# A change to a kernel

A Trainium2 kernel in Tile for eight cores. Each change is traced through the code before it is run; then its result is given, and at the end why.

## The inputs

From the reference program:

~~~python
D_MODEL = 1024
BATCH = 1
SEQ = 2048
DEPTH = 1
N_META = 16
MIX_WIDTH = 2 * D_MODEL
DN_HEAD_DIM = 128
DN_WIDTH = D_MODEL
DN_HEADS = DN_WIDTH // DN_HEAD_DIM
DN_CONV = 4
CHUNK = 64
SC_WIDTH = MIX_WIDTH - DN_WIDTH
SC_CONV = 3
EPS = 1e-6
SPLITS = (
    3 * DN_WIDTH,
    4 * DN_WIDTH,
    4 * DN_WIDTH + DN_HEADS,
    4 * DN_WIDTH + 2 * DN_HEADS,
    4 * DN_WIDTH + 2 * DN_HEADS + SC_WIDTH,
    4 * DN_WIDTH + 2 * DN_HEADS + 2 * SC_WIDTH,
    4 * DN_WIDTH + 2 * DN_HEADS + 3 * SC_WIDTH,
)
IN_COLS = 4 * DN_WIDTH + 2 * DN_HEADS + 4 * SC_WIDTH
kernel_name = "hymba_gdn_shortconv_hybrid"
_drawn_inputs = setup_float32
def setup_float32(seed: int = 0) -> dict:
    key = jax.random.key(0)
    ks = jax.random.split(key, 12)
    x = jax.random.normal(ks[0], (BATCH, SEQ, D_MODEL), jnp.float32)
    meta_tokens = jax.random.normal(ks[1], (N_META, D_MODEL), jnp.float32)
    norm_g = 1.0 + 0.02 * jax.random.normal(ks[2], (DEPTH, D_MODEL), jnp.float32)
    w_in = jax.random.normal(ks[3], (DEPTH, D_MODEL, IN_COLS), jnp.float32) * (D_MODEL ** -0.5)
    dn_conv_w = jax.random.normal(ks[4], (DEPTH, DN_CONV, 3 * DN_WIDTH), jnp.float32) * (DN_CONV ** -0.5)
    dn_A_log = jnp.log(jax.random.uniform(ks[5], (DEPTH, DN_HEADS), jnp.float32, 1.0, 16.0))
    dt = jnp.exp(jax.random.uniform(ks[6], (DEPTH, DN_HEADS), jnp.float32, np.log(1e-3), np.log(1e-1)))
    dn_dt_bias = dt + jnp.log(-jnp.expm1(-dt))
    dn_out_g = 1.0 + 0.02 * jax.random.normal(ks[7], (DEPTH, DN_HEAD_DIM), jnp.float32)
    sc_conv_w = jax.random.normal(ks[8], (DEPTH, SC_CONV, SC_WIDTH), jnp.float32) * (SC_CONV ** -0.5)
    w_out = jax.random.normal(ks[9], (DEPTH, MIX_WIDTH, D_MODEL), jnp.float32) * (MIX_WIDTH ** -0.5)
    final_g = 1.0 + 0.02 * jax.random.normal(ks[10], (D_MODEL,), jnp.float32)
    return {"x": x, "meta_tokens": meta_tokens, "norm_g": norm_g, "w_in": w_in,
            "dn_conv_w": dn_conv_w, "dn_A_log": dn_A_log, "dn_dt_bias": dn_dt_bias,
            "dn_out_g": dn_out_g, "sc_conv_w": sc_conv_w, "w_out": w_out, "final_g": final_g}
def setup_float32(seed=0):
    import zlib
    import numpy as np
    out = dict(_drawn_inputs(seed))
    spreads = {}
    factors = {'meta_tokens': 3.271, 'norm_g': 2.956, 'dn_out_g': 7.781, 'final_g': 2.921}
    for name, (base, spread) in spreads.items():
        noise = np.random.default_rng([zlib.crc32(name.encode()), seed]).standard_normal(out[name].shape)
        drawn = base * np.exp(spread * noise) if base else spread * noise
        out[name] = __import__('jax').numpy.asarray(drawn.astype(out[name].dtype))
    for name, factor in factors.items():
        out[name] = (out[name] * factor).astype(out[name].dtype)
    return out
def setup_inputs():
    return {k: jnp.asarray(v).astype(jnp.bfloat16) for k, v in setup_float32(0).items()}
~~~

## The kernel

This version passes the check below.

~~~python
import numpy as np
import ml_dtypes
import concourse.bass as bass
from concourse import mybir
from concourse.libnrt import PhysicalAddress, physical_to_logical_core_id
from concourse.replica_groups import get_dma_mask_from_physical
BF = mybir.dt.bfloat16
F32 = mybir.dt.float32
ALU = mybir.AluOpType
ACTF = mybir.ActivationFunctionType
GROUP = [list(range(8))]
D = 1024
NM = 16
NT = 17
POS = NT * 128
EPS = 1e-6
LEVELS = (2, 4, 8, 16, 32, 64)
NEG = -1e30
def input_shard_spec():
    return {}
def _consts():
    i = np.arange(128)
    ident = np.eye(128, dtype=np.float32)
    cum = (i[:, None] <= i[None, :]).astype(np.float32)
    strict = np.where(i[None, :] > i[:, None], 0.0, NEG).astype(np.float32)
    incl = np.where(i[None, :] >= i[:, None], 0.0, NEG).astype(np.float32)
    m1t = ((i[None, :] == i[:, None] + 1) & (i[:, None] % 2 == 0)).astype(np.float32)
    lev = []
    for b in LEVELS[:-1]:
        kb, ib = i[:, None] // b, i[None, :] // b
        lev.append(((kb + 1 == ib) & (kb % 2 == 0)).astype(np.float32))
    bf = np.concatenate([ident, strict, incl, m1t] + lev, axis=1)
    return bf.astype(ml_dtypes.bfloat16), cum
class Sched:
    def __init__(self):
        self.t = 0.0
        self.eng = {"A": 0.0, "D": 0.0, "P": 0.0, "X": 0.0}
        self.ev = {}
        self.chains = []
    def add(self, prio, gen):
        self.chains.append([prio, 0.0, None, gen])
    def run(self):
        while self.chains:
            ok = []
            for c in self.chains:
                if c[2] is not None and c[2] in self.ev:
                    c[1] = max(c[1], self.ev[c[2]])
                    c[2] = None
                if c[2] is None:
                    ok.append(c)
            rdy = [c for c in ok if c[1] <= self.t]
            if rdy:
                c = min(rdy, key=lambda c: c[0])
            else:
                c = min(ok, key=lambda c: c[1])
                self.t = max(self.t, c[1])
            try:
                r = next(c[3])
            except StopIteration:
                self.chains = [d for d in self.chains if d is not c]
                continue
            if r[0] == "wait":
                c[2] = r[1]
            elif r[0] == "sig":
                self.ev[r[1]] = max(self.t, c[1])
            elif r[0] == "bg":
                now = max(self.t, c[1])
                for e, d in r[2]:
                    now = max(now + 0.12, self.eng[e]) + d
                    self.eng[e] = now
                self.ev[r[1]] = now + 0.1
            else:
                self.t += r[0]
                now = self.t
                for e, d in r[1]:
                    if e == "X":
                        now += d
                        continue
                    now = max(now + 0.12, self.eng[e]) + d
                    self.eng[e] = now
                c[1] = now + 0.1 if r[1] else self.t
                for e, d in (r[2] if len(r) > 2 else ()):
                    self.eng[e] = max(self.eng[e], self.t) + d
def kernel(tc, ins, outs):
    nc = tc.nc
    out = outs[0]
    V, S, P, T = nc.vector, nc.scalar, nc.gpsimd, nc.tensor
    x, w_in, w_out = ins["x"], ins["w_in"], ins["w_out"]
    pid = nc.partition_id()
    cbf, cf32 = _consts()
    cbf_d = nc.inline_tensor(cbf, name="cbf")
    cf32_d = nc.inline_tensor(cf32, name="cf32")
    def after(inst, dep):
        tc.add_manual_dep(inst.ins, dep.ins.name,
                          mybir.DependencyInfo(mybir.DependencyClass.Sync, mybir.DependencyReason.DATA), reason="order")
    with (
        tc.sbuf_pool(name="big", bufs=1) as big,
        tc.sbuf_pool(name="work", bufs=2) as work,
        tc.psum_pool(name="ps", bufs=1) as ps,
    ):
        xo = big.tile([128, 2, D], BF, name="xo")
        nc.sync.dma_start(out=xo[:, 0, :], in_=x[0, bass.ds(pid * 128, 128), :])
        C = big.tile([128, cbf.shape[1]], BF, name="C")
        nc.scalar.dma_start(out=C[:, 0:512], in_=cbf_d[:, 0:512])
        pr = big.tile([24, 128], BF, name="pr")
        nc.scalar.dma_start(out=pr[0:8, :], in_=ins["norm_g"][0].rearrange("(k p) -> k p", p=128))
        nc.sync.dma_start(out=xo[:, 1, :], in_=x[0, bass.ds(pid * 128 + 1024, 128), :])
        ident = C[:, 0:128]
        strict = C[:, 128:256]
        incl = C[:, 256:384]
        m1t = C[:, 384:512]
        levm = {b: C[:, 512 + 128 * n:640 + 128 * n] for n, b in enumerate(LEVELS[:-1])}
        xm = big.tile([NM, D], BF, name="xm", tag="mixc1")
        nc.scalar.dma_start(out=xm[:], in_=ins["meta_tokens"][:, :])
        wv = w_in[0].rearrange("(k p) c -> p k c", p=128)
        wqkv = big.tile([128, 3, 8, 128], BF, name="wqkv", tag="wqkv")
        wab = big.tile([128, 8, 16], BF, name="wab")
        for s in (2, 1, 0):
            if s == 0:
                nc.sync.dma_start(out=wab[:], in_=wv[:, :, 4096:4112])
            nc.sync.dma_start(out=wqkv[:, s], in_=wv[:, :, bass.ds(pid * 128 + s * 1024, 128)])
        cw = ins["dn_conv_w"]
        for j in range(4):
            nc.sync.dma_start(
                out=pr[8 + 3 * j:11 + 3 * j, :],
                in_=cw[0, j].rearrange("(s c) -> s c", s=3)[:, bass.ds(pid * 128, 128)],
            )
        nc.sync.dma_start(out=pr[20:23, :], in_=ins["sc_conv_w"][0, :, bass.ds(pid * 128, 128)])
        nc.sync.dma_start(out=pr[23:24, :], in_=ins["dn_out_g"][:, :])
        hd = big.tile([128, 2], BF, name="hd")
        nc.scalar.dma_start(out=hd[:, 0:1], in_=ins["dn_A_log"][0:1, bass.ds(pid, 1)].to_broadcast([128, 1]))
        nc.scalar.dma_start(out=hd[:, 1:2], in_=ins["dn_dt_bias"][0:1, bass.ds(pid, 1)].to_broadcast([128, 1]))
        onesf = big.tile([128, 128], F32, name="onesf")
        ones1 = big.tile([128, 1], BF, name="ones1")
        V.memset(ones1[:], 1.0)
        mhalf = big.tile([128, 4], F32, name="mhalf")
        V.memset(mhalf[:], -0.5)
        eb = big.tile([128, 1], F32, name="eb")
        V.memset(eb[:], EPS)
        hm = big.tile([128, 8, 128], BF, name="hm", tag="hm")
        V.memset(hm[:], 0.0)
        V.memset(onesf[:], 1.0)
        hmine = [big.tile([128, 8, 128], BF, name=f"hmine{i}", tag=f"hmine{i}") for i in range(2)]
        hx = [big.tile([128, 8, 8, 128], BF, name=f"hx{i}", tag=f"hx{i}") for i in range(2)]
        def rsq(a):
            p, n = a.shape
            P.tensor_scalar(a, a, EPS, None, ALU.add)
            P.tensor_tensor(a, a, mhalf[0:p, 0:n], ALU.pow)
        def stats(src, n):
            ss = work.tile([128, 1], F32, name="ss", bufs=3)
            xs = work.tile([128, D], BF, name="xs", tag="xs", bufs=3)
            S.activation(xs[:n], src, ACTF.Square, scale=1.0 / 32, accum_out=ss[:n])
            rsq(ss[:n])
            return xs, ss
        def scaled(src, n, st):
            xs, ss = st
            V.tensor_scalar(xs[:n], src, ss[:n], None, ALU.mult)
            return xs
        ms = tc.manual_schedule(engines={mybir.EngineType.PE, mybir.EngineType.DVE, mybir.EngineType.Pool, mybir.EngineType.Activation})
        ms.__enter__()
        BT = ("mm", "mm", "dA", "dA", "dB", "dB")
        bank_n = [0]
        def bank(shape, name):
            tag = BT[bank_n[0] % 6]
            bank_n[0] += 1
            return ps.tile(shape, F32, name=name, tag=tag, bufs=2)
        def transp(xs, n, k0, k1):
            pt = bank([128, 4, 128], "pt")
            for k in range(k0, k1):
                T.matmul(pt[:, k - k0, 0:n], lhsT=xs[:n, k * 128:(k + 1) * 128],
                         rhs=ident[0:n, 0:n], start=True, stop=True)
            return pt
        hdf = big.tile([128, 2], F32, name="hdf")
        na = big.tile([128, 1], F32, name="na")
        st0 = stats(xo[:, 0, :], 128)
        st1 = stats(xo[:, 1, :], 128)
        stm = stats(xm[:], NM)
        xs0 = scaled(xo[:, 0, :], 128, st0)
        pp = ps.tile([128, 24], F32, name="pp", tag="s", bufs=1)
        T.matmul(pp[:, 0:8], lhsT=pr[0:8, :], rhs=ident[0:8, 0:8], start=True, stop=True)
        gT = big.tile([128, 8], F32, name="gT")
        V.tensor_copy(gT[:], pp[:, 0:8])
        PIECES = ((0, 0, 2), (0, 2, 5), (0, 5, 8), (1, 0, 4), (1, 4, 8))
        abm = big.tile([128, 8, 3, 2], F32, name="abm")
        abr = big.tile([128, 8, 3, 2], F32, name="abr")
        sp = big.tile([128, 2, NT], F32, name="sp")
        def exchange(dst, src):
            with tc.collective(replica_groups=GROUP, shared_outs=[dst], sems=1) as cc:
                cc.remote_dma_broadcast_einops(dst, src, remote_sem=cc.sems[0], rearrange="R p S c -> S p R c")
                cc.wait_inc(cc.sems[0], 16, acquire=[dst])
        bc = []
        xss = {0: xs0}
        with tc.collective(replica_groups=GROUP, shared_outs=[hx[0][:], hx[1][:]], sems=len(PIECES)) as cc:
            for n, (i, k0, k1) in enumerate(PIECES):
                if i not in xss:
                    xss[i] = scaled(xo[:, i, :], 128, st1)
                pt = transp(xss[i], 128, k0, k1)
                V.tensor_tensor(hmine[i][:, k0:k1, :], pt[:, 0:k1 - k0, :],
                                gT[:, k0:k1].unsqueeze(2).to_broadcast([128, k1 - k0, 128]), ALU.mult)
                cc.remote_dma_broadcast_einops(
                    hx[i][:, :, k0:k1, :].rearrange("p r k t -> p r (k t)"),
                    hmine[i][:, k0:k1, :].rearrange("p k t -> p (k t)"),
                    remote_sem=cc.sems[n], repeat="R p c -> S p R c")
                bc.append(cc.last_trigger)
            for n, (i, k0, k1) in enumerate(PIECES):
                cc.wait_inc(cc.sems[n], 16, acquire=[hx[i][:, :, k0:k1, :]])
        prT = big.tile([128, 24], F32, name="prT")
        dog = prT[:, 23:24]
        xs = scaled(xm[:], NM, stm)
        pt = ps.tile([128, 8, NM], F32, name="ptm", tag="s", bufs=1)
        for k in range(8):
            T.matmul(pt[:, k, :], lhsT=xs[:NM, k * 128:(k + 1) * 128], rhs=ident[0:NM, 0:NM], start=True, stop=True)
        V.tensor_tensor(hm[:, :, 112:128], pt[:], gT[:].unsqueeze(2).to_broadcast([128, 8, NM]), ALU.mult)
        pab = ps.tile([128, 3, 16], F32, name="pab", tag="o", bufs=1)
        for i in range(3):
            for k in range(8):
                T.matmul(pab[:, i, :], lhsT=hmine[i][:, k, :] if i < 2 else hm[:, k, :], rhs=wab[:, k, :], start=(k == 0), stop=(k == 7))
        V.tensor_copy(abm[:].rearrange("p s i h -> p i h s"), pab[:].rearrange("p i (h s) -> p i h s", h=2))
        exchange(abr[:].rearrange("p r i h -> p r (i h)"), abm[:].rearrange("p s i h -> p s (i h)"))
        def params():
            pp = ps.tile([128, 24], F32, name="pp2", tag="s", bufs=1)
            T.matmul(pp[:], lhsT=pr[:], rhs=ident[0:24, 0:24], start=True, stop=True)
            V.tensor_copy(prT[:, 8:20], pp[:, 8:20])
            V.tensor_scalar(prT[:, 20:23], pp[:, 20:23], 0.5, None, ALU.mult)
            V.tensor_copy(prT[:, 23:24], pp[:, 23:24])
            V.tensor_copy(hdf[:], hd[:])
            S.activation(na[:], hdf[:, 0:1], ACTF.Exp)
            V.tensor_scalar(na[:], na[:], -1.0, None, ALU.mult)
        def late(o, i_, n=2):
            after(nc.sync.dma_start(out=o, in_=i_), bc[n])
        cum = big.tile([128, 128], F32, name="cum")
        late(cum[:], cf32_d[:, :])
        wz = big.tile([128, 8, 128], BF, name="wz")
        late(wz[:], wv[:, :, bass.ds(pid * 128 + 3072, 128)], 4)
        wsc = big.tile([128, 4, 8, 128], BF, name="wsc")
        for s in (1, 2, 0, 3):
            late(wsc[:, s], wv[:, :, bass.ds(pid * 128 + 4112 + s * 1024, 128)], 4)
        late(C[:, 512:], cbf_d[:, 512:], 4)
        wo = big.tile([128, 16, D], BF, name="wo")
        wov = w_out[0].rearrange("(k p) c -> p k c", p=128)
        for n in (2, 3, 0, 1):
            late(wo[:, 4 * n:4 * n + 4, :], wov[:, 4 * n:4 * n + 4, :], 4)
        fg = big.tile([128, D], BF, name="fg")
        late(fg[:], ins["final_g"][:].unsqueeze(0).to_broadcast([128, D]), 4)
        qk = big.tile([128, 2, POS], BF, name="qk")
        vT = big.tile([128, POS], BF, name="vT")
        P.memset(qk[:, :, 0:112], 0.0)
        P.memset(vT[:, 0:112], 0.0)
        pre = [big.tile([128, 3 + NM + 2048], BF, name=f"pre{s}", tag=f"pre{s}") for s in range(3)]
        for s in range(3):
            P.memset(pre[s][:, 0:3], 0.0)
        G = big.tile([128, 2, NT], F32, name="G")
        g = big.tile([128, NT], F32, name="g")
        def gates_g():
            for h, sc, bi in ((0, 1.0, hdf[:, 1:2]), (1, -1.0, 0.0)):
                S.activation(sp[:, h, 0:1], abr[:, 0, 2, h:h + 1], ACTF.Softplus, scale=sc, bias=bi)
                S.activation(sp[:, h, 1:17].rearrange("p (i r) -> p r i", i=2), abr[:, :, 0:2, h], ACTF.Softplus, scale=sc, bias=bi)
            V.tensor_scalar(g[:], sp[:, 0, :], na[:], None, ALU.mult)
        def gates_cum():
            pg = ps.tile([128, 2, NT], F32, name="pg", tag="s", bufs=1)
            T.matmul(pg[:, 0, :], lhsT=cum[:], rhs=g[:], start=True, stop=True)
            T.matmul(pg[:, 1, :], lhsT=onesf[:], rhs=g[:], start=True, stop=True)
            V.tensor_copy(G[:], pg[:])
        pss = ps.tile([128, 2, NT], F32, name="pss", tag="o", bufs=1)
        zs = big.tile([128, 2048], BF, name="zs")
        def rhs_of(wi, k):
            w = wi - 1
            return hx[w // 2][:, 4 * (w % 2):4 * (w % 2) + 4, k, :]
        def gproj(w, wi, dst_ps):
            for k in range(8):
                rhs = hm[:, k, 112:128] if wi == 0 else rhs_of(wi, k)
                T.matmul(dst_ps, lhsT=w[:, k, :], rhs=rhs, start=(k == 0), stop=(k == 7))
                if wi:
                    yield (0.263, ())
            if wi == 0:
                yield (0.2, ())
        def drain(gen):
            for _ in gen:
                pass
        def span(wi):
            return (0, NM) if wi == 0 else (NM + 512 * (wi - 1), 512)
        taps = lambda s: [prT[:, 8 + 3 * j + s:9 + 3 * j + s] for j in range(4)]
        lag = []
        def conv(wi, s, pm):
            t0, n = span(wi)
            S.copy(pre[s][:, 3 + t0:3 + t0 + n], pm[:, 0:n])
            cv = work.tile([128, 512], BF, name="cv", tag="cv", bufs=5)
            tp = taps(s)
            S.activation(cv[:, 0:n], pm[:, 0:n], ACTF.Copy, scale=tp[3])
            if wi:
                c0 = work.tile([128, 512], BF, name="c0", tag="cv", bufs=5)
                P.tensor_tensor(c0[:, 0:n], pre[s][:, t0:t0 + n], tp[0].to_broadcast([128, n]), ALU.mult)
            def tap(j):
                V.scalar_tensor_tensor(cv[:, 0:n], pre[s][:, t0 + j:t0 + j + n], tp[j], cv[:, 0:n], ALU.mult, ALU.add)
            def fin():
                if wi:
                    V.tensor_tensor(cv[:, 0:n], cv[:, 0:n], c0[:, 0:n], ALU.add)
                else:
                    tap(0)
                dst = (qk[:, s, :] if s < 2 else vT[:])[:, 112 + t0:112 + t0 + n]
                S.activation(dst, cv[:, 0:n], ACTF.Silu)
                if s == 0:
                    pend.append(squares(wi))
            lag.append([lambda: tap(2), lambda: tap(1), fin])
            step_conv()
        def step_conv():
            for one in list(lag):
                one.pop(0)()
                if not one:
                    lag.remove(one)
        def squares(wi):
            t0, n = span(wi)
            lo, hi = (0, 128) if wi == 0 else (112 + t0, 112 + t0 + n)
            sqk = work.tile([128, 2, 512], BF, name="sqk", tag="xs", bufs=3)
            V.tensor_tensor(sqk[:, :, 0:hi - lo], qk[:, :, lo:hi], qk[:, :, lo:hi], ALU.mult)
            return sqk, lo, hi
        def ssq(args):
            sqk, lo, hi = args
            for c in range(lo // 128, hi // 128):
                for s in range(2):
                    T.matmul(pss[:, s, c:c + 1], lhsT=sqk[:, s, c * 128 - lo:(c + 1) * 128 - lo], rhs=ones1[:],
                             start=True, stop=True)
        def z_window(wi):
            pz = bank([128, 512], "pz")
            drain(gproj(wz, wi, pz[:]))
            S.activation(zs[:, 512 * (wi - 1):512 * wi], pz[:], ACTF.Silu)
        pend = []
        pms = {}
        for n, (i, k0, k1) in enumerate(PIECES[:3]):
            if n == 2:
                params()
                pm0 = ps.tile([128, 3, 16], F32, name="pm0", tag="s", bufs=1)
                for s in (2, 1, 0):
                    drain(gproj(wqkv[:, s], 0, pm0[:, s, :]))
            for wi in (1, 2):
                for s in (2, 1, 0):
                    if k0 == 0:
                        pms[wi, s] = bank([128, 512], "pm")
                    for k in range(k0, k1):
                        T.matmul(pms[wi, s][:], lhsT=wqkv[:, s, k, :], rhs=rhs_of(wi, k), start=(k == 0), stop=(k == 7))
        gates_g()
        for s in (2, 1, 0):
            conv(0, s, pm0[:, s, :])
        for wi in (1, 2):
            for s in (2, 1, 0):
                conv(wi, s, pms[wi, s])
        for wi in (3, 4):
            for s in (2, 1, 0):
                pm = bank([128, 512], "pm")
                drain(gproj(wqkv[:, s], wi, pm[:]))
                conv(wi, s, pm)
            if wi == 4:
                step_conv()
                step_conv()
            z_window(2 * wi - 5)
            if wi == 3:
                for _ in range(2):
                    ssq(pend.pop(0))
                gates_cum()
            else:
                ssq(pend.pop(0))
                ssq(pend.pop(0))
            z_window(2 * wi - 4)
        mixc = [big.tile([128, 8, 128], BF, name=f"mixc{i}", tag=f"mixc{i}") for i in range(2)]
        mixall = big.tile([128, 3, 8, 128], BF, name="mixall", tag="wqkv")
        mixd = [mixall[:, 0], mixall[:, 1]]
        mixcr = [big.tile([128, 8, 128], BF, name=f"mixcr{i}", tag=f"hmine{i}") for i in range(2)]
        mixdr = [big.tile([128, 8, 128], BF, name="mixdr0", tag="hm")[:], mixall[:, 2]]
        fin = [nc.dram_tensor(f"fin{i}", [8, 128, D], BF) for i in range(2)]
        blk = tc.collective(replica_groups=GROUP, sems=6, shared_outs=[
            mixcr[0][:], mixcr[1][:], mixdr[0], mixdr[1], fin[0][:, :, :], fin[1][:, :, :]])
        cx = blk.__enter__()
        def exch(k, dst, src):
            inc = cx.remote_dma_broadcast_einops(dst, src, remote_sem=cx.sems[k], rearrange="R p S c -> S p R c")
            cx.wait_inc(cx.sems[k], inc, acquire=[dst])
        def gather(i, of):
            total = 0
            for arm in tc.SwitchCoreId([mybir.EngineType.Pool], n=256):
                chip = int(arm) % 128 // 8 * 8
                me = arm.logical % 8
                by_rank = {physical_to_logical_core_id(chip + k, arm.node_id_4) % 8: chip + k for k in range(8)}
                to = PhysicalAddress.from_phys(by_rank[0], node_id=arm.node_id_4)
                masks = [get_dma_mask_from_physical(by_rank[r], by_rank[0]) for r in range(8)]
                cx.remote_dma(fin[i][me], of, remote_sem=cx.sems[4 + i], pid=to.pnc, routing_id=to.rid,
                              dma_engine_mask=masks[me])
                if me == 0:
                    cx.wait_inc(cx.sems[4 + i], sum(bin(m).count("1") for m in masks), acquire=[fin[i][:, :, :]])
            with tc.If(pid == 0):
                nc.sync.dma_start(out=out[0, i * 1024:(i + 1) * 1024, :], in_=fin[i][:, :, :].rearrange("r p c -> (r p) c"))
        hf = [big.tile([128, D], F32, name=f"hf{i}", tag=f"pre{i + 1}") for i in range(2)]
        ch = big.tile([128, 2 + NM + 2048], BF, name="ch", tag="pre0")
        def fbank(name):
            return ps.tile([128, 512], F32, name=name, tag="mm", bufs=2)
        def mixc_at(wi):
            w = wi - 1
            return mixc[w // 2][:, 4 * (w % 2):4 * (w % 2) + 4, :].rearrange("p s t -> p (s t)")
        def sc_chain():
            P.memset(ch[:, 0:2], 0.0)
            for wi in range(5):
                t0, n = span(wi)
                pc = fbank("pc")
                yield from gproj(wsc[:, 1], wi, pc[:, 0:n])
                scc = work.tile([128, 512], BF, name="scc", tag="cv", bufs=5)
                S.copy(scc[:, 0:n], pc[:, 0:n])
                ph = fbank("ph")
                yield from gproj(wsc[:, 2], wi, ph[:, 0:n])
                V.tensor_tensor(ch[:, 2 + t0:2 + t0 + n], ph[:, 0:n], scc[:, 0:n], ALU.mult)
                if wi == 0:
                    continue
                y = work.tile([128, 512], BF, name="y", tag="cv", bufs=5)
                V.tensor_scalar(y[:], ch[:, t0:t0 + n], prT[:, 20:21], None, ALU.mult)
                for j in range(1, 3):
                    V.scalar_tensor_tensor(y[:], ch[:, t0 + j:t0 + j + n], prT[:, 20 + j:21 + j], y[:], ALU.mult, ALU.add)
                pb = fbank("pb")
                yield from gproj(wsc[:, 0], wi, pb[:])
                V.tensor_tensor(mixc_at(wi), pb[:], y[:], ALU.mult)
                yield (0, (), [("D", 3.0), ("A", 0.5)])
            yield ("sig", "schb")
            for wi in range(1, 5):
                pz = fbank("pzz")
                yield from gproj(wsc[:, 3], wi, pz[:])
                th = work.tile([128, 512], BF, name="th", bufs=1)
                S.activation(th[:], pz[:], ACTF.Tanh, scale=0.5)
                V.scalar_tensor_tensor(th[:], th[:], 1.0, pz[:], ALU.add, ALU.mult)
                P.tensor_tensor(mixc_at(wi), mixc_at(wi), th[:], ALU.mult)
                yield (0, (), [("D", 0.7), ("A", 0.5), ("P", 1.1)])
                if wi in (2, 4):
                    i = wi // 2 - 1
                    exch(i, mixcr[i][:], mixc[i][:])
                    if wi == 2:
                        yield ("sig", "mixcr0")
            for i in range(2):
                for q in range(2):
                    pw = yield from out_half(mixcr[i], 1, q)
                    V.tensor_tensor(hf[i][:, q * 512:(q + 1) * 512], pw[:], xo[:, i, q * 512:(q + 1) * 512], ALU.add)
                    yield (0, (), [("D", 0.6)])
                yield ("sig", f"osc{i}")
        def out_half(mr, s, q):
            pw = fbank("pw")
            for r in range(8):
                T.matmul(pw[:], lhsT=mr[:, r, :], rhs=wo[:, s * 8 + r, q * 512:(q + 1) * 512],
                         start=(r == 0), stop=(r == 7))
                yield (0.263, ())
            return pw
        def out_chain():
            for i in range(2):
                yield ("wait", f"osc{i}")
                yield ("wait", f"mixd{i}")
                yield (0, [("X", 3.0)])
                h = hf[i]
                for q in range(2):
                    pw = yield from out_half(mixdr[i], 0, q)
                    V.tensor_tensor(h[:, q * 512:(q + 1) * 512], pw[:], h[:, q * 512:(q + 1) * 512], ALU.add)
                    yield (0, (), [("D", 0.6)])
                ss = work.tile([128, 1], F32, name="ss", bufs=3)
                of = work.tile([128, D], BF, name="of", tag="xs", bufs=3)
                S.activation(of[:], h[:], ACTF.Square, scale=1.0 / 32, accum_out=ss[:])
                yield (0, [("D", 0.6), ("A", 1.1)])
                rsq(ss[:])
                yield (0, [("P", 0.8)])
                V.scalar_tensor_tensor(of[:], h[:], ss[:], fg[:], ALU.mult, ALU.mult)
                gather(i, of[:])
                yield (0, (), [("D", 1.2)])
        gd = {}
        def gates_chain():
            def sm(name, shape=(128, NT)):
                gd[name] = big.tile(list(shape), F32, name=name)
                return gd[name]
            lnr = sm("lnr", (128, 2, NT))
            yield (0, [("X", 2.5)])
            while pend:
                ssq(pend.pop(0))
            S.activation(lnr[:], pss[:], ACTF.Ln, bias=eb[:])
            Gc, Gt = G[:, 0, :], G[:, 1, :]
            e = sm("e", (128, 2, NT))
            ehl = gd["ehl"] = big.tile([128, 2, 2, NT], BF, name="ehl")
            b1 = sm("b1")
            gb = sm("gb")
            V.tensor_tensor(gb[:], Gc, sp[:, 1, :], ALU.subtract)
            V.scalar_tensor_tensor(e[:, 1, :], lnr[:, 1, :], -0.5, gb[:], ALU.mult, ALU.add)
            V.scalar_tensor_tensor(b1[:], lnr[:, 1, :], -0.5, Gc, ALU.mult, ALU.subtract)
            V.scalar_tensor_tensor(e[:, 0, :], lnr[:, 0, :], -0.5, Gc, ALU.mult, ALU.add)
            V.tensor_scalar(e[:, 0, :], e[:, 0, :], -0.5 * float(np.log(128.0)), None, ALU.add)
            V.tensor_copy(ehl[:, 0], e[:])
            V.tensor_tensor(ehl[:, 1], e[:], ehl[:, 0], ALU.subtract)
            yield (0.2, [("A", 1.6), ("D", 0.9)])
            yield ("sig", "gates")
            tmp = sm("tmp")
            V.tensor_tensor(tmp[:], Gt, b1[:], ALU.add)
            s2 = sm("s2")
            S.activation(s2[:], e[:, 1, :], ACTF.Exp)
            V.tensor_scalar(s2[:], s2[:], -1.0, None, ALU.mult)
            skd = sm("skd")
            S.activation(skd[:], tmp[:], ACTF.Exp)
            beta = sm("beta")
            S.activation(beta[:], sp[:, 1, :], ACTF.Exp, scale=-1.0)
            gl = sm("gl")
            S.activation(gl[:], Gt, ACTF.Exp)
            yield (0, (), [("A", 0.4)])
        yfull = {}
        for b in LEVELS:
            for par in range(2):
                yt = big.tile([128, 4, 128], BF, name=f"yf{b}_{par}")
                P.memset(yt[:], 0.0)
                yfull[b, par] = yt
        Sf = big.tile([128, 128], F32, name="Sf")
        V.memset(Sf[:], 0.0)
        class Grp:
            def __init__(self, gi, cs):
                self.gi, self.cs, self.n = gi, cs, len(cs)
                self.np = 0
            def t(self, name):
                return name if self.n > 1 else name + "_0"
            @property
            def b(self):
                return 2 if self.n > 1 else 1
            @property
            def b3(self):
                return 3 if self.n > 1 else 1
            @property
            def b4(self):
                return 4 if self.n > 1 else 1
            def ps(self, shape, name):
                if self.n > 1:
                    return ps.tile(shape, F32, name=name, tag="dA" if self.gi % 2 else "dB", bufs=2)
                self.np += 1
                return ps.tile(shape, F32, name=name, tag="so"[self.np % 2], bufs=1)
        def chain(G_):
            cs, n, dp = G_.cs, G_.n, G_.ps
            p0, p1, W = cs[0] * 128, (cs[-1] + 1) * 128, n * 128
            f = n / 4
            yield ("wait", "gates")
            ehl, b1, skd, s2, beta = gd["ehl"], gd["b1"], gd["skd"], gd["s2"], gd["beta"]
            pe1 = dp([128, 4, 128], "pe1")
            T.matmul(pe1[:, 0:n, :], lhsT=ident, rhs=strict.unsqueeze(1).to_broadcast([128, n, 128]), start=True, stop=False,
                     skip_group_check=True)
            for m, c in enumerate(cs):
                for t in range(2):
                    T.matmul(pe1[:, m, :], lhsT=ehl[:, t, 1, c:c + 1].to_broadcast([128, 128]), rhs=ident,
                             start=False, stop=(t == 1), skip_group_check=True)
            D1 = work.tile([128, n, 128], BF, name="D1", tag=G_.t("D1"), bufs=G_.b)
            for m, c in enumerate(cs):
                S.activation(D1[:, m, :], pe1[:, m, :], ACTF.Exp, bias=b1[:, c:c + 1])
            yield (0.8 * f, (), [("A", 1.0 * f)])
            pe2 = dp([128, 4, 128], "pe2")
            for m, c in enumerate(cs):
                for t in range(2):
                    T.matmul(pe2[:, m, :], lhsT=ehl[:, t, 0, c:c + 1].to_broadcast([128, 128]), rhs=ident,
                             start=(m == 0 and t == 0), stop=(t == 1), skip_group_check=True)
            F = work.tile([128, W], BF, name="F", tag=G_.t("F"), bufs=G_.b3)
            S.activation(F[:, 0:W], pe2[:, 0:n, :].rearrange("p c t -> p (c t)"), ACTF.Exp)
            qd = F
            P.tensor_tensor(qd[:, 0:W], qk[:, 0, p0:p1], F[:, 0:W], ALU.mult)
            yield (0.53 * f, [("A", 0.48 * f)], [("P", 1.1 * f)])
            nT = work.tile([128, n, 128], BF, name="nT", tag=G_.t("nT"), bufs=G_.b)
            kq = work.tile([128, n, 2, 128], BF, name="kq", tag=G_.t("kq"), bufs=G_.b4)
            T.matmul(pe2[:, 0:n, :], lhsT=ident, rhs=incl.unsqueeze(1).to_broadcast([128, n, 128]), start=False, stop=True,
                     skip_group_check=True)
            D2 = work.tile([128, n, 128], BF, name="D2", tag=G_.t("D2"), bufs=G_.b)
            for m, c in enumerate(cs):
                S.activation(D2[:, m, :], pe2[:, m, :], ACTF.Exp, bias=b1[:, c:c + 1])
            yield (0.26 * f, [("A", 1.0 * f)])
            for h in range(0, n, 2):
                m2 = min(2, n - h)
                pk = dp([128, 2, 256], "pk")
                for m in range(h, h + m2):
                    c = cs[m]
                    T.matmul(pk[:, m - h, :], lhsT=qk[:, 1, c * 128:(c + 1) * 128], rhs=qk[:, :, c * 128:(c + 1) * 128],
                             start=True, stop=True)
                V.scalar_tensor_tensor(nT[:, h:h + m2, :], pk[:, 0:m2, 128:256], -1.0, D1[:, h:h + m2, :], ALU.mult, ALU.mult)
                V.tensor_tensor(kq[:, h:h + m2, 1, :], pk[:, 0:m2, 0:128], D2[:, h:h + m2, :], ALU.mult)
                yield (0.26, [("D", 0.35), ("D", 0.35)] if h or n == 1 else (), [] if h or n == 1 else [("D", 0.7)])
            nTb = {}
            def mask(b, eng):
                nTb[b] = work.tile([128, n, 128], BF, name="nTb", tag=G_.t("nTb"), bufs=6 if n > 1 else 3)
                eng.tensor_tensor(nTb[b][:], nT[:], levm[b].unsqueeze(1).to_broadcast([128, n, 128]), ALU.mult)
            XX = work.tile([128, 2, n, 128], BF, name="XX", tag=G_.t("XX"), bufs=G_.b)
            V.tensor_tensor(XX[:, 1, 0:n, :], nT[:, 0:n, :], m1t.unsqueeze(1).to_broadcast([128, n, 128]), ALU.mult)
            V.tensor_tensor(XX[:, 1, 0:n, :], XX[:, 1, 0:n, :], ident.unsqueeze(1).to_broadcast([128, n, 128]), ALU.add)
            yield ("bg", f"init{G_.gi}", [("D", 0.34 * f), ("D", 0.34 * f)])
            mask(2, V)
            yield ("bg", f"m{G_.gi}_2", [("D", 0.34 * f)])
            mask(4, V)
            yield ("bg", f"m{G_.gi}_4", [("D", 0.34 * f)])
            mask(8, P)
            yield ("bg", f"m{G_.gi}_8", [("P", 1.1 * f)])
            vn = work.tile([128, n, 2, 128], BF, name="vn", tag=G_.t("vn"), bufs=G_.b)
            for h in range(0, n, 2):
                m2 = min(2, n - h)
                pt = dp([128, 2, 256], "ptk")
                for m in range(h, h + m2):
                    c = cs[m]
                    T.matmul(pt[:, m - h, 0:128], lhsT=qk[:, 1, c * 128:(c + 1) * 128], rhs=ident, start=True, stop=True)
                    T.matmul(pt[:, m - h, 128:256], lhsT=vT[:, c * 128:(c + 1) * 128], rhs=ident, start=True, stop=True)
                    S.activation(vn[:, m, 0, :], pt[:, m - h, 128:256], ACTF.Copy, scale=beta[:, c:c + 1])
                c = cs[h]
                V.tensor_tensor(vn[:, h:h + m2, 1, :], pt[:, 0:m2, 0:128], s2[:, c:c + m2].unsqueeze(2).to_broadcast([128, m2, 128]), ALU.mult)
                V.tensor_tensor(kq[:, h:h + m2, 0, :], pt[:, 0:m2, 0:128], skd[:, c:c + m2].unsqueeze(2).to_broadcast([128, m2, 128]), ALU.mult)
                yield (0.26, (), [("A", 0.5), ("D", 0.7)])
            yield ("wait", f"init{G_.gi}")
            px = dp([128, 4, 128], "px")
            for m in range(n):
                T.matmul(px[:, m, :], lhsT=XX[:, 1, m, :], rhs=ident, start=True, stop=True)
            S.copy(XX[:, 0, 0:n, :], px[:, 0:n, :])
            yield (0.26 * f, [("A", 0.48 * f)])
            vX0 = XX[:]
            for b in LEVELS:
                if n == 1 and b >= NM:
                    break
                nb = 64 // b
                Y = yfull[b, G_.gi % 2]
                vX = XX[:].rearrange("p s c (m two b) -> p s c m two b", two=2, b=b)
                vY = Y[:].rearrange("p c (m two b) -> p c m two b", two=2, b=b)
                py = dp([128, 4, 64], "py")
                if b == 64:
                    for m in range(n):
                        T.matmul(py[64:128, m, :], lhsT=nT[0:64, m, 64:128], rhs=XX[0:64, 0, m, 0:64], start=True, stop=True)
                    S.copy(Y[64:128, 0:n, 0:64], py[64:128, 0:n, :])
                else:
                    yield ("wait", f"m{G_.gi}_{b}")
                    for m in range(n):
                        T.matmul(py[:, m, :], lhsT=nTb[b][:, m, :], rhs=vX[:, 0, m, :, 0, :], start=True, stop=True)
                    S.copy(vY[:, 0:n, :, 0, :], py[:, 0:n, :].rearrange("p c (m b) -> p c m b", b=b))
                if n > 1 and b in (4, 8):
                    mask(4 * b, P)
                    yield ("bg", f"m{G_.gi}_{4 * b}", [("P", 1.1 * f)])
                yield (0.14 * f, [("A", 0.33)])
                pz = dp([128, 2, 4, 64], "pz2")
                for m in range(n):
                    T.matmul(pz[:, 1, m, :], lhsT=Y[:, m, :], rhs=vX[:, 1, m, :, 1, :], start=True, stop=True)
                if b == 64:
                    V.tensor_tensor(vX[:, 1, 0:n, 0, 1, :], pz[:, 1, 0:n, :], vX[:, 1, 0:n, 0, 1, :], ALU.add)
                    yield (0.14 * f, [("D", 0.34)])
                    break
                for m in range(n):
                    T.matmul(pz[:, 0, m, :], lhsT=XX[:, 1, m, :], rhs=vY[:, m, :, 0, :], start=True, stop=True)
                a = XX[:]
                both = bass.AP(a.tensor, a.offset, [a.ap[0], [n * 128 + b, 2], [2 * b, n * nb], [1, b]])
                src = pz[:, :, 0:n, :].rearrange("p s c (m b) -> p s (c m) b", b=b)
                V.tensor_tensor(both, src, both, ALU.add)
                yield (0.28 * f, [("D", 0.6)])
            uw = work.tile([128, n, 2, 128], BF, name="uw", tag=G_.t("uw"), bufs=G_.b3)
            at = work.tile([128, n, 128], BF, name="at", tag=G_.t("at"), bufs=G_.b3)
            qe = work.tile([128, n, 128], BF, name="qe", tag=G_.t("qe"), bufs=G_.b3)
            for h in range(0, n, 2):
                m2 = min(2, n - h)
                pu = dp([128, 2, 256], "pu")
                for m in range(h, h + m2):
                    T.matmul(pu[:, m - h, :], lhsT=XX[:, 1, m, :], rhs=vn[:, m, :, :], start=True, stop=True)
                S.copy(uw[:, h:h + m2, :, :], pu[:, 0:m2, :].rearrange("p c (s d) -> p c s d", s=2))
                yield (0.26, [("A", 0.48)] if h or n == 1 else (), [] if h else [("A", 0.48)])
            for h in range(0, n, 2):
                m2 = min(2, n - h)
                pa = dp([128, 2, 256], "pa")
                for m in range(h, h + m2):
                    T.matmul(pa[:, m - h, :], lhsT=uw[:, m, 1, :], rhs=kq[:, m, :, :], start=True, stop=True)
                S.copy(at[:, h:h + m2, :], pa[:, 0:m2, 0:128])
                V.tensor_tensor(qe[:, h:h + m2, :], pa[:, 0:m2, 128:256],
                                qd[:, h * 128:(h + m2) * 128].rearrange("p (c d) -> p c d", d=128), ALU.add)
                yield (0.26, [("A", 0.34)], [("D", 0.34)])
            G_.kq, G_.uw, G_.at, G_.qe = kq, uw, at, qe
            yield ("sig", f"uw{G_.gi}")
        Sbs = {}
        def scan_chain(groups):
            for G_ in groups:
                yield ("wait", f"uw{G_.gi}")
                gl = gd["gl"]
                for m, c in enumerate(G_.cs):
                    if c < NT - 1:
                        pS = ps.tile([128, 128], F32, name="pS", tag="so"[c % 2] if c > 8 else "s", bufs=1)[:]
                        T.matmul(pS, lhsT=G_.kq[:, m, 0, :], rhs=G_.uw[:, m, 0, :], start=True, stop=(c == 0))
                        if c > 0:
                            T.matmul(pS, lhsT=G_.at[:, m, :], rhs=Sbs[c][:], start=False, stop=True)
                        Sb = work.tile([128, 128], BF, name="Sb", bufs=8)
                        V.scalar_tensor_tensor(Sb[:], Sf[:], gl[:, c:c + 1], pS, ALU.mult, ALU.add)
                        V.scalar_tensor_tensor(Sf[:], Sf[:], gl[:, c:c + 1], pS, ALU.mult, ALU.add)
                        Sbs[c + 1] = Sb
                        yield (0.13, [("D", 0.27)], [("D", 0.27)])
                    yield ("sig", f"S{c}")
        def o_unit(G_, m0, w, tag, bufs):
            c0 = G_.cs[m0]
            yield ("wait", f"S{c0 + w - 2}")
            po = ps.tile([128, 4, 128], F32, name="po", tag=tag, bufs=bufs)
            for j in range(w):
                m = m0 + j
                T.matmul(po[:, j, :], lhsT=G_.kq[:, m, 1, :], rhs=G_.uw[:, m, 0, :], start=True, stop=False)
                T.matmul(po[:, j, :], lhsT=G_.qe[:, m, :], rhs=Sbs[c0 + j][:], start=False, stop=True)
            so = work.tile([128, 2], F32, name="so", bufs=4)
            og = work.tile([128, 2, 128], BF, name="og", bufs=3)
            for j in range(w):
                S.activation(og[:, j, :], po[:, j, :], ACTF.Square, scale=float(128 ** -0.5), accum_out=so[:, j:j + 1])
            yield (0.13 * w, [("A", 0.25 * w)])
            rsq(so[:, 0:w])
            yield (0, [("P", 0.8)])
            for j in range(w):
                S.activation(og[:, j, :], po[:, j, :], ACTF.Copy, scale=so[:, j:j + 1])
            yield (0, [("A", 0.25 * w)])
            for j in range(w):
                T.matmul(po[:, 2 + j, :], lhsT=og[:, j, :], rhs=ident, start=True, stop=True)
            i, s0 = (c0 - 1) // 8, (c0 - 1) % 8
            V.scalar_tensor_tensor(mixd[i][:, s0:s0 + w, :], po[:, 2:2 + w, :], dog,
                                   zs[:, (c0 - 1) * 128:(c0 - 1 + w) * 128].rearrange("p (c t) -> p c t", t=128),
                                   ALU.mult, ALU.mult)
            yield (0.07 * w, [("D", 0.2 * w)])
            if s0 + w == 8:
                exch(2 + i, mixdr[i], mixd[i])
                yield ("sig", f"mixd{i}")
        def seq(*chains):
            for one in chains:
                yield from one
        g0 = Grp(0, [0])
        gs = [Grp(1 + i, list(range(1 + 4 * i, 5 + 4 * i))) for i in range(4)]
        def chain2(a, b):
            yield from chain(a)
            yield from chain(b)
        sched = Sched()
        sched.add(0, gates_chain())
        sched.add(1, scan_chain([g0] + gs))
        sched.add(2, seq(*(o_unit(o, m0, 2, "o", 1) for o in gs[0:2] for m0 in (0, 2))))
        for m0, w, gi, tag in ((0, 2, 2, "dA"), (2, 2, 2, "dA"), (0, 2, 3, "dB"), (2, 1, 3, "dB"), (3, 1, 3, "mm")):
            sched.add(2.1, o_unit(gs[gi], m0, w, tag, 2))
        sched.add(3, chain2(gs[0], gs[2]))
        sched.add(4, chain2(gs[1], gs[3]))
        sched.add(3.5, chain(g0))
        sched.add(5, out_chain())
        sched.add(6, sc_chain())
        sched.run()
        blk.__exit__(None, None, None)
        ms.__exit__(None, None, None)
~~~

## The check

Each version is built for the chip and then run in the instruction-level simulator with its race detector on. The run must end, and the outputs must be finite and agree with the reference within bounds. A version can fail by a data race, a semaphore race, a deadlock, NaN or inf, wrong values, a read of memory that it has not written, or a refusal by the build. The simulator fills memory that was never written with NaN and refuses most reads of bytes that still belong to an earlier tile. Tile gives a tile its slot at its first write; tiles of one tag take their slots in the order in which the code first writes them, while other ready work may be reordered; a deadlock over slots is found when the kernel is built. The race detector takes semaphore waits and drains, with what follows from them, as order. Queue order serves between TensorE's matmuls and transposes, except in the row-tile case below; on another engine it does not order a compute instruction's write after an earlier compute instruction's read, whatever the distance. It also counts as data races, when nothing orders them, two engines on one PSUM bank and 32-partition quadrant, reads included; two matmuls from different row tiles of one tiling mode into one bank and quadrant; and two Pool instructions in which different Q7 cores both read or both write the same 16 partitions, the cores being counted from each operand's start partition. A wait on an engine's compute instruction covers its earlier compute instructions. Most reads of SBUF or PSUM bytes last written under another tensor's name are refused, padding included.

## Change 1, to the kernel above

~~~diff
--- before.py
+++ after.py
@@ -366,28 +366,37 @@
         mixd = [mixall[:, 0], mixall[:, 1]]
         mixcr = [big.tile([128, 8, 128], BF, name=f"mixcr{i}", tag=f"hmine{i}") for i in range(2)]
         mixdr = [big.tile([128, 8, 128], BF, name="mixdr0", tag="hm")[:], mixall[:, 2]]
-        fin = [nc.dram_tensor(f"fin{i}", [8, 128, D], BF) for i in range(2)]
-        blk = tc.collective(replica_groups=GROUP, sems=6, shared_outs=[
-            mixcr[0][:], mixcr[1][:], mixdr[0], mixdr[1], fin[0][:, :, :], fin[1][:, :, :]])
+        OUTP = ((0, 128, 0), (1024, 64, 0), (1536, 64, 64))
+        fin = [nc.dram_tensor(f"fin{i}", [8, n, D], BF) for i, (_, n, _) in enumerate(OUTP)]
+        blk = tc.collective(replica_groups=GROUP, sems=9, shared_outs=[
+            mixcr[0][:], mixcr[1][:], mixdr[0], mixdr[1], *(f[:, :, :] for f in fin)])
         cx = blk.__enter__()
-        def exch(k, dst, src):
-            inc = cx.remote_dma_broadcast_einops(dst, src, remote_sem=cx.sems[k], rearrange="R p S c -> S p R c")
-            cx.wait_inc(cx.sems[k], inc, acquire=[dst])
+        def exch(k, w, mr, src):
+            if w == 0:
+                dst = mr[:, :, :]
+            else:
+                dst = mr[:, :, 64 * (w - 1):64 * w]
+                src = src[:, 4 * (w - 1):4 * w, :].rearrange("p c (u t) -> p (c u) t", t=64)
+            inc = cx.remote_dma_broadcast_einops(dst, src, remote_sem=cx.sems[k + w], rearrange="R p S c -> S p R c")
+            cx.wait_inc(cx.sems[k + w], inc, acquire=[dst])
         def gather(i, of):
-            total = 0
+            t0, n, _ = OUTP[i]
             for arm in tc.SwitchCoreId([mybir.EngineType.Pool], n=256):
                 chip = int(arm) % 128 // 8 * 8
                 me = arm.logical % 8
                 by_rank = {physical_to_logical_core_id(chip + k, arm.node_id_4) % 8: chip + k for k in range(8)}
                 to = PhysicalAddress.from_phys(by_rank[0], node_id=arm.node_id_4)
                 masks = [get_dma_mask_from_physical(by_rank[r], by_rank[0]) for r in range(8)]
-                cx.remote_dma(fin[i][me], of, remote_sem=cx.sems[4 + i], pid=to.pnc, routing_id=to.rid,
+                cx.remote_dma(fin[i][me], of, remote_sem=cx.sems[6 + i], pid=to.pnc, routing_id=to.rid,
                               dma_engine_mask=masks[me])
                 if me == 0:
-                    cx.wait_inc(cx.sems[4 + i], sum(bin(m).count("1") for m in masks), acquire=[fin[i][:, :, :]])
+                    cx.wait_inc(cx.sems[6 + i], sum(bin(m).count("1") for m in masks), acquire=[fin[i][:, :, :]])
             with tc.If(pid == 0):
-                nc.sync.dma_start(out=out[0, i * 1024:(i + 1) * 1024, :], in_=fin[i][:, :, :].rearrange("r p c -> (r p) c"))
-        hf = [big.tile([128, D], F32, name=f"hf{i}", tag=f"pre{i + 1}") for i in range(2)]
+                nc.sync.dma_start(out=out[0, t0:t0 + 8 * n, :], in_=fin[i][:, :, :].rearrange("r p c -> (r p) c"))
+        hg = big.tile([128, D], F32, name="hg", tag="pre1")
+        xo2 = big.tile([128, D], BF, name="xo2", tag="pre2")
+        for q in range(2):
+            nc.sync.dma_start(out=xo2[64 * q:64 * q + 64, :], in_=x[0, bass.ds(pid * 64 + 1024 + 512 * q, 64), :])
         ch = big.tile([128, 2 + NM + 2048], BF, name="ch", tag="pre0")
         def fbank(name):
             return ps.tile([128, 512], F32, name=name, tag="mm", bufs=2)
@@ -424,43 +433,54 @@
                 V.scalar_tensor_tensor(th[:], th[:], 1.0, pz[:], ALU.add, ALU.mult)
                 P.tensor_tensor(mixc_at(wi), mixc_at(wi), th[:], ALU.mult)
                 yield (0, (), [("D", 0.7), ("A", 0.5), ("P", 1.1)])
-                if wi in (2, 4):
-                    i = wi // 2 - 1
-                    exch(i, mixcr[i][:], mixc[i][:])
-                    if wi == 2:
-                        yield ("sig", "mixcr0")
-            for i in range(2):
-                for q in range(2):
-                    pw = yield from out_half(mixcr[i], 1, q)
-                    V.tensor_tensor(hf[i][:, q * 512:(q + 1) * 512], pw[:], xo[:, i, q * 512:(q + 1) * 512], ALU.add)
-                    yield (0, (), [("D", 0.6)])
-                yield ("sig", f"osc{i}")
-        def out_half(mr, s, q):
-            pw = fbank("pw")
+                if wi >= 2:
+                    exch(0, wi - 2, mixcr[wi > 2], mixc[wi > 2])
+                if wi == 2:
+                    yield ("sig", "mixcr0")
+            yield (0, [("X", 3.0)])
+            yield ("wait", "out0")
+            for q in range(2):
+                pw1.append(fbank("pw"))
+                yield from out_acc(pw1[q], q, mixcr[1], 1, xo2, True)
+            yield ("sig", "osc1")
+        pw1 = []
+        def out_acc(pw, q, mr, s, res, first, p0=0, p1=128):
+            o = pw[p0:p1, :]
             for r in range(8):
-                T.matmul(pw[:], lhsT=mr[:, r, :], rhs=wo[:, s * 8 + r, q * 512:(q + 1) * 512],
-                         start=(r == 0), stop=(r == 7))
+                T.matmul(o, lhsT=mr[:, r, p0:p1], rhs=wo[:, s * 8 + r, q * 512:(q + 1) * 512],
+                         start=first and r == 0, stop=(s == 0 and r == 7), skip_group_check=True)
                 yield (0.263, ())
-            return pw
-        def out_chain():
-            for i in range(2):
-                yield ("wait", f"osc{i}")
-                yield ("wait", f"mixd{i}")
-                yield (0, [("X", 3.0)])
-                h = hf[i]
-                for q in range(2):
-                    pw = yield from out_half(mixdr[i], 0, q)
-                    V.tensor_tensor(h[:, q * 512:(q + 1) * 512], pw[:], h[:, q * 512:(q + 1) * 512], ALU.add)
-                    yield (0, (), [("D", 0.6)])
-                ss = work.tile([128, 1], F32, name="ss", bufs=3)
-                of = work.tile([128, D], BF, name="of", tag="xs", bufs=3)
-                S.activation(of[:], h[:], ACTF.Square, scale=1.0 / 32, accum_out=ss[:])
-                yield (0, [("D", 0.6), ("A", 1.1)])
-                rsq(ss[:])
-                yield (0, [("P", 0.8)])
-                V.scalar_tensor_tensor(of[:], h[:], ss[:], fg[:], ALU.mult, ALU.mult)
-                gather(i, of[:])
-                yield (0, (), [("D", 1.2)])
+            if res is not None:
+                T.matmul(o, lhsT=ident, rhs=res[:, q * 512:(q + 1) * 512], start=False, stop=False, skip_group_check=True)
+                yield (0.263, ())
+        def out_chain(i):
+            t0, n, p0 = OUTP[i]
+            p1 = p0 + n
+            yield ("wait", "mixcr0" if i == 0 else "osc1")
+            yield ("wait", f"mixd{i}")
+            yield (0, [("X", 3.0)])
+            ss = work.tile([128, 2], F32, name="ss2", bufs=3)
+            of = work.tile([128, D], BF, name="of", tag="xs", bufs=3)
+            for q in range(2):
+                if i == 0:
+                    pw = fbank("pw")
+                    yield from out_acc(pw, q, mixcr[0], 1, xo[:, 0, :], True)
+                else:
+                    pw = pw1[q]
+                yield from out_acc(pw, q, mixdr[i > 0], 0, None, False, p0, p1)
+                cols = slice(q * 512, (q + 1) * 512)
+                S.activation(of[p0:p1, cols], pw[p0:p1, :], ACTF.Square, scale=1.0 / 32, accum_out=ss[p0:p1, q:q + 1])
+                V.tensor_tensor(hg[p0:p1, cols], pw[p0:p1, :], fg[p0:p1, cols], ALU.mult)
+                yield (0, [("A", 0.57)], [("D", 0.6)])
+            yield ("sig", f"out{i}")
+            a = ss[p0:p1, 0:1]
+            P.tensor_scalar(a, a, ss[p0:p1, 1:2], EPS, ALU.add, ALU.add)
+            P.tensor_tensor(a, a, mhalf[p0:p1, 0:1], ALU.pow)
+            yield (0, [("P", 0.9)])
+            V.tensor_scalar(of[p0:p1, 0:512], hg[p0:p1, 0:512], a, None, ALU.mult)
+            S.activation(of[p0:p1, 512:], hg[p0:p1, 512:], ACTF.Copy, scale=a)
+            gather(i, of[p0:p1, :])
+            yield (0, (), [("D", 0.5), ("A", 0.5)])
         gd = {}
         def gates_chain():
             def sm(name, shape=(128, NT)):
@@ -677,6 +697,7 @@
                         Sbs[c + 1] = Sb
                         yield (0.13, [("D", 0.27)], [("D", 0.27)])
                     yield ("sig", f"S{c}")
+        left = [8, 4, 4]
         def o_unit(G_, m0, w, tag, bufs):
             c0 = G_.cs[m0]
             yield ("wait", f"S{c0 + w - 2}")
@@ -702,9 +723,11 @@
                                    zs[:, (c0 - 1) * 128:(c0 - 1 + w) * 128].rearrange("p (c t) -> p c t", t=128),
                                    ALU.mult, ALU.mult)
             yield (0.07 * w, [("D", 0.2 * w)])
-            if s0 + w == 8:
-                exch(2 + i, mixdr[i], mixd[i])
-                yield ("sig", f"mixd{i}")
+            wd = 0 if i == 0 else 1 + s0 // 4
+            left[wd] -= w
+            if left[wd] == 0:
+                exch(3, wd, mixdr[i], mixd[i])
+                yield ("sig", f"mixd{wd}")
         def seq(*chains):
             for one in chains:
                 yield from one
@@ -717,12 +740,14 @@
         sched.add(0, gates_chain())
         sched.add(1, scan_chain([g0] + gs))
         sched.add(2, seq(*(o_unit(o, m0, 2, "o", 1) for o in gs[0:2] for m0 in (0, 2))))
-        for m0, w, gi, tag in ((0, 2, 2, "dA"), (2, 2, 2, "dA"), (0, 2, 3, "dB"), (2, 1, 3, "dB"), (3, 1, 3, "mm")):
+        for m0, w, gi, tag in ((0, 2, 2, "dA"), (2, 2, 2, "dA"), (0, 2, 3, "dB"), (2, 1, 3, "dB"), (3, 1, 3, "dA")):
             sched.add(2.1, o_unit(gs[gi], m0, w, tag, 2))
         sched.add(3, chain2(gs[0], gs[2]))
         sched.add(4, chain2(gs[1], gs[3]))
         sched.add(3.5, chain(g0))
-        sched.add(5, out_chain())
+        sched.add(4.5, out_chain(0))
+        sched.add(2.2, out_chain(1))
+        sched.add(2.3, out_chain(2))
         sched.add(6, sc_chain())
         sched.run()
         blk.__exit__(None, None, None)
~~~

### Trace

1. Hunks in order.
 - `OUTP` gives three output windows. `fin` becomes three DRAM tensors `[8,128|64|64,D]`, and `sems` goes 6→9.
 - `exch` takes a window `w`, halves `mr` by 64 columns for w>0, and uses semaphore `k + w`. `gather` uses `6 + i`.
 - `hg` (tag `pre1`) replaces `hf`; `xo2` (tag `pre2`) is loaded by two sync DMAs.
 - `sc_chain` sends windows at wi 2, 3, 4, waits for `out0`, then fills two held `mm` banks `pw1`.
 - `out_acc` accumulates both halves and the residual in PSUM. `out_chain(i)` runs three times with `ss2`, `of` (tag `xs`) and partition range p0:p1.
 - `left` counts o_unit columns. The last o_unit moves from `mm` to `dA`. The out chains get priorities 4.5, 2.2 and 2.3.

2. Semaphores. `exch(0, wi - 2, …)` uses 0, 1, 2; `exch(3, wd, …)` uses 3, 4, 5; `gather` uses 6, 7, 8. That is nine, each with one stream and one wait, so no count can be filled by another transfer.

3. Shapes in `exch`. For w=1, `src[:, 0:4, :]` is [128,4,128] and becomes [128,8,64] by `"p c (u t) -> p (c u) t"`. The destination `mr[:, :, 0:64]` is [128,8,64]. Piece S holds positions 1024+64S onward. For w=2 the base is 1536 and the columns are 64:128. `xo2` loads rows `pid * 64 + 1024 + 512 * q` into partitions 64q, and `out[0, t0:t0 + 8 * n]` takes 8×64 rows from 1024 and 1536. Token, residual and output rows agree. For w=0, `mixc[0]` is passed without `[:]`, unlike before; whether the helper takes a tile object is not printed.

4. `left`: gs[0] and gs[1] have s0 = 0, 2, 4, 6 with w=2, so 8 reaches 0. gs[2] has s0 = 0, 2, so left[1] goes 4→0. gs[3] has s0 = 4, 6, 7 with w = 2, 1, 1, so left[2] goes 4→0. Each `mixd{wd}` is signalled once.

5. Does `Sched` run out of runnable chains? `sc_chain` waits for `out0`; chain 0 waits for `mixcr0` (signalled at wi=2) and `mixd0`. Chains 1 and 2 wait for `osc1`, which follows `out0`. There is no cycle.

6. PSUM tag `mm`, two slots. While `sc_chain` is inside a `pzz`, chain 0 takes the other slot for `pw`. Chain 0's second `pw` comes after ACT and DVE readers of the first are emitted, and a later `pzz` after the readers of the previous one. Each chain needs one slot at a time. `pw1[0]` and `pw1[1]` then take both slots, after `out0`, when chain 0's reads have been emitted; nothing uses `mm` afterwards, since the last o_unit moved away. No slot cycle appears here.

7. Tag `dA` now serves three o_units: gs[2] twice, then c=16. If c=16 wrote `po` before either gs[2] unit emitted its transposes, PE order would deadlock. The units wait for S9, S11 and S15. S9 to S15 is six scan steps of at least 0.13+0.12+0.27+0.1 = 0.62, about 3.7, plus any wait for `uw4`. A unit takes about 0.26+0.72+1.02+0.72 = 2.7 without backlog, and its priority 2.1 beats the chains from 2.2 up. Only one of the two slots must be free. A Pool backlog could eat the margin, but gs[3]'s chain has lower priority than gs[2]'s and tends to delay S13 onward. Not proven, yet likely sound.

8. Accumulation. `pw1` opens with `start=first and r == 0` over 128 partitions, so the bits of all four quadrants and 512 columns are set. The M=64 matmuls into 0:64 or 64:128 have start False and add, as the Trainium skill's PSUM page states for set bits. No other start hits these banks. All have K=128, hence one row tile. `lhsT=mr[:, r, p0:p1]` gives 64 columns for a 64-partition output.

9. Bank conflicts: ACT Square and DVE multiply both read `pw[p0:p1]`; chain 2's PE writes go to quadrants 2–3 while chain 1 reads 0–1. Accesses of two different engines within one tensor's bank are serialized by Tile, and distinct quadrants do not collide.

10. `hg` is shared. Chain 0 signals `out0` before its reads of `hg` are emitted. Can chain 1 overwrite it first? Chain 1 needs `osc1`, which takes 2×9 matmuls at 0.263, about 4.7, after `out0`; chain 0's continuation needs only the Pool step, about 1.1 plus backlog, and outranks `sc_chain`. The reads are emitted first, and their WAR order is tracked. Chains 1 and 2 use disjoint partitions.

11. Pool at start partition 64. Chain 2's `tensor_scalar` and `pow` on `ss[64:128]` and `mhalf[64:128, …]` use cores 0–3 on partitions that full-width Pool ops give to cores 4–7. Is there an order? Its input comes from ACT Square, after `mixd2`'s exchange, after the DVE write fed by ACT's `scale=so`, which waited on the last o_unit's Pool `pow`; that wait covers earlier Pool instructions. Chain 0's `pow` is waited on by its ACT Copy, queued before chain 2's Square. Chain 1 touches only partitions 0–63. No later full-width Pool compute appears. Ordered.

12. Operands. Pool touches only SBUF. DVE `hg` multiply has one PSUM and one SBUF input. `fg`, `hg`, `a` start at p0, one quadrant. Statistics: two halves of sum/1024, plus EPS, power −0.5: the same norm. Both `xo2` halves are written before its full read, after `pre2`'s readers. `hg` at 4096 B fits `pre1` (4134 B). Three `of` tiles fit three `xs` slots; the `sqk` tiles end in `ssq`.

13. Earlier `gather(0)`: core 0 waits for sends from all cores, which need only `mixcr0` and `mixd0`, issued earlier by every core in the same order. Later exchanges are not needed by that wait.

14. Weighing. No certain fault was found. The riskiest new access is Pool at partition 64, closed by the ACT wait on the last `so` power; next are the third `dA` bank, closed only by timing, and the bare `mixc[0]` argument. The forecast is a pass.

Verdict before the run: it passes the check (chance of passing: 75 in 100).

### Result

The version passed the check.

## Why change 1 passed

A near version deadlocked:

~~~text
concourse.bass_interp.DeadlockException: Deadlock detected!
Tile pw_1893 (needed by I-1894, InstMatmult from kernel.py::449) is waiting for a slot of tag 'mm' of pool 'ps' (bufs=2); all of that tag's slots are held by pw_1529, pw_1617.
If the tiles on a line above must be live at the same time, raise bufs= for their tag or give some of them another tag.
Core 0, ins I-1895, InstMatmult from kernel.py::449 deadlocked waiting for instruction I-1894, InstMatmult from kernel.py::449 to start in instruction I-1895
Core 0, ins I-1897, InstMatmult from kernel.py::674 deadlocked waiting for instruction I-1895, InstMatmult from kernel.py::449 to start in instruction I-1897
[cut]
~~~

From that version to this one:

~~~diff
--- before.py
+++ after.py
@@ -439,4 +439,5 @@
                     yield ("sig", "mixcr0")
             yield (0, [("X", 3.0)])
+            yield ("wait", "out0")
             for q in range(2):
                 pw1.append(fbank("pw"))
@@ -472,4 +473,5 @@
                 V.tensor_tensor(hg[p0:p1, cols], pw[p0:p1, :], fg[p0:p1, cols], ALU.mult)
                 yield (0, [("A", 0.57)], [("D", 0.6)])
+            yield ("sig", f"out{i}")
             a = ss[p0:p1, 0:1]
             P.tensor_scalar(a, a, ss[p0:p1, 1:2], EPS, ALU.add, ALU.add)
~~~

The break point is tag `mm`, with two slots. `sc_chain` fills both with `pw1[0]` and `pw1[1]` and holds them until `out_chain(1)` and `out_chain(2)` read them. `out_chain(0)` also needs `mm` for its two `pw` tiles. It can start late, since it waits for `mixd0`.

In the near version nothing stopped `sc_chain` from reaching `pw1` first. The message shows `pw_1893` waiting for a slot of tag `mm` while `pw_1529` and `pw_1617` hold both. Only `pw1` and chain 0 name a tile `pw`. Once chain 0 has taken one, each `yield (0.263, ())` leaves it ready at a priority above `sc_chain`, so its readers are emitted before `sc_chain` can run again. An unread chain 0 tile therefore cannot block `sc_chain`: the holders are the `pw1` tiles and the waiter is chain 0's `pw`. Its matmul blocks the in-order PE queue: I-1895 waits for I-1894 and I-1897 for I-1895. I-1897, from line 674, is by the line counts of the diffs a solve chain's `pa` matmul, work that `mixd1` or `mixd2` needs before `pw1` can be read and released.

Here `yield ("wait", "out0")` stands before the first `fbank("pw")` of `pw1`. `yield ("sig", f"out{i}")` comes after chain 0's Square and multiply have been emitted for both halves. Both of chain 0's banks therefore have all their readers ahead of `pw1`, and no later code takes `mm`, because the c=16 unit moved to `dA`. The deciding rule is in the code and the message: two slots, and PE issues in written order.

On a chip. No chip run of this version is shown, and a pass in the simulator leaves that open.

The trace in hindsight. The forecast was right. Steps 5 and 6 decided it: `sc_chain` waits for `out0`, chain 0's reads are emitted by then, and `pw1` takes both `mm` slots last. Step 14 ranks Pool at partition 64 first, while the near run shows that the `mm` slots were the sharper risk. The pass settles two doubts: step 7's third `dA` bank, which rested on modelled times, and step 3's bare `mixc[0]`, whose helper is not printed. For step 10's `hg` reuse the pass shows only that this schedule works.

To carry over. When a change holds PSUM tiles across scheduler chains until late work reads them, count the tag's slots and, where the held tiles take them all, check that every other user of the tag has emitted its readers before the held tiles are first written, or writes only after the held tiles' readers are emitted.
